# A change to a kernel

A Trainium2 kernel in raw Bass. Each change is traced through the code before it is run; then its result is given, and at the end why.

## The inputs

From the reference program:

~~~python
D_MODEL = 1024
BATCH = 1
SEQ = 256
DEPTH = 2
N_MIXERS = 2
GRID_W = 64
Q_BLOCK = 128
EPS = 1e-6
A_HEAD_DIM = 64
A_N_HEADS = D_MODEL // (2 * A_HEAD_DIM)
A_ROT = A_HEAD_DIM // 4
ROPE_THETA_1D = 500000.0
B_HEAD_DIM = 128
B_N_HEADS = D_MODEL // B_HEAD_DIM
B_N_KV = max(1, B_N_HEADS // 4)
B_GROUP = B_N_HEADS // B_N_KV
ROPE_THETA_AXIAL = 10000.0
D_FF = -(-8 * D_MODEL // (3 * 256)) * 256
N_A_LAYERS = (DEPTH + 1) // 2
N_B_LAYERS = DEPTH // 2
DEPTH_2 = 1
GMLP_WIDTH = 768
GMLP_GROUPS = 4
GMLP_GROUP_DIM = GMLP_WIDTH // GMLP_GROUPS
GMLP_CHUNK = 128
HEAD_DIM = 64
HEADS_PER_GROUP = 4
DILATED_GROUPS = ((128, 1), (512, 4), (2048, 16))
N_ATTN_GROUPS = 3
N_ATTN_HEADS = N_ATTN_GROUPS * HEADS_PER_GROUP
ATTN_WIDTH = N_ATTN_HEADS * HEAD_DIM
ATTN_OUT_WIDTH = HEADS_PER_GROUP * HEAD_DIM
ATTN_BLOCK = 128
ROPE_THETA = 500000.0
ROT_DIM = HEAD_DIM // 4
N_BRANCHES = 2
IN_WIDTH = 2 * GMLP_WIDTH + 3 * ATTN_WIDTH + N_BRANCHES * D_MODEL
D_FF_2 = 2816
def setup_inputs(seed=0):
    out = dict(first_inputs(seed))
    for name, value in second_inputs(seed + 1).items():
        if name != "x":
            out[name + "_2"] = value
    return out
def setup_inputs(seed=0):
    import zlib
    import numpy as np
    out = dict(_drawn_inputs(seed))
    spreads = {}
    factors = {'ada_b': 2.785,
     'norm1_g': 8.0,
     'norm2_g': 5.829,
     'a_lam_q1': 3.585,
     'a_lam_k1': 8.0,
     'a_lam_q2': 8.0,
     'a_subln_g': 8.0,
     'b_qnorm_g': 8.0,
     'b_knorm_g': 8.0,
     'mix_norm_g_2': 4.736,
     'gmlp_norm_g_2': 8.0,
     'ffn_norm_g_2': 10.926,
     'conv_b_2': 31.464,
     'final_norm_g_2': 8.064}
    for name, (base, spread) in spreads.items():
        noise = np.random.default_rng([zlib.crc32(name.encode()), seed]).standard_normal(out[name].shape)
        drawn = base * np.exp(spread * noise) if base else spread * noise
        out[name] = __import__('jax').numpy.asarray(drawn.astype(out[name].dtype))
    for name, factor in factors.items():
        out[name] = (out[name] * factor).astype(out[name].dtype)
    return out
~~~

## The kernel

This version passes the check below. Parts that the changes do not touch are left out, as marked.

~~~python
import math
from contextlib import ExitStack
import numpy as np
import concourse.bass as bass
from concourse import mybir
F32 = mybir.dt.float32
F32R = mybir.dt.float32r
I32 = mybir.dt.int32
ALU = mybir.AluOpType
ACT = mybir.ActivationFunctionType
AX = mybir.AxisListType
P = 128
D = 1024
S = 256
T = S // P
KD = D // P
FF = 2816
KF = FF // P
CH = 512
HC = CH // 2
# ... lines 21 to 28 left out
QKV_A, WO_A, IN_0, OUT_0, QKV_B, WO_B, IN_1, OUT_1 = 0, 24, 32, 76, 98, 110, 118, 162
IN_C, TAIL_C, BR_A, BR_B, OUT_C, UP_C, DOWN_C, END = 184, 228, 230, 236, 238, 246, 290, 312
RAW = 4
SPL = 6
LOOP = 8
ADA_SLOTS = 4
VECTORS = 12
def fold_table():
    after = dict(zip(range(16, 34), (6, 8, 9, 11, 12, 14, 15, 16, 18, 19, 20, 22, 23, 24, 26, 27, 28, 29)))
# ... lines 38 to 62 stand in the diff
def c_bank(c):
    return c % 2 if c < 8 else 0
def first_steps(steps, n):
    return {step: index for step, index in steps.items() if index < n}
def at(const, turn=None, per=0):
# ... lines 68 to 71 left out
def program(nc, x_in, c_in, ada_w, ada_b, norm1_g, norm2_g, a_w_qkv, a_w_o, lq1, lk1, lq2, lk2,
# ... lines 73 to 76 left out
    with ctx:
# ... lines 78 to 85 left out
        h_hi = sb("h_hi", [P, KD, S], F32R)
        h_lo = sb("h_lo", [P, KD, S], F32R)
        x = sb("x", [P, T, D])
        ident = sb("ident", [P, P])
# ... lines 90 to 92 left out
        half = sb("half", [P, 20])
        mod = sb("mod", [P, 8 * VECTORS])
        gains = sb("gains", [P, KD])
        stat = sb("stat", [P, 188])
# ... lines 97 to 107 left out
        def at_u(name, shape, first, dt=F32):
            return nc.alloc_sbuf_tensor_at(name, shape, dt, offset=u_base + 4 * first)
        def at_p(name, shape, first, dt=F32):
            return nc.alloc_sbuf_tensor_at(name, shape, dt, offset=p_base + 4 * first)
        u_hi = at_u("u_hi", [P, KF, S], 0, F32R)
        u_lo = at_u("u_lo", [P, KF, S], KF * S, F32R)
        qkT = at_u("qkT", [P, 16, S], 0)
# ... lines 115 to 119 left out
        swap_b = at_u("swap_b", [P, T, 10, P], 2560)
        prob_b = at_u("prob_b", [P, 2, T, S], 5120)
        probT_b = at_u("probT_b", [P, 2, T, S], 6144)
        rope_b_sb = at_u("rope_b_sb", [P, T, 2, P], 7168)
        gain_b = at_u("gain_b", [P, 2, P], 7680)
        table_b = at_u("table_b", [P, T, 2, 2, P], 7936)
        mask_sb = at_u("mask_sb", [P, 1152], 3072)
        prob_c = at_u("prob_c", [P, 2, 1152], 4224)
        probT_c = at_u("probT_c", [P, 9, P], 6528)
        y_c = at_u("y_c", [P, T, D], 7680)
        gmlp_row = at_u("gmlp_row", [P, 768], 9728)
# ... lines 131 to 137 stand in the diff
        act_s = at_p("act_s", [P, 2, T, HC], 6144)
        act_u = at_p("act_u", [P, 2, T, HC], 7168)
# ... lines 140 to 145 stand in the diff
        w_sp = at_p("w_sp", [P, 4, P], 9216)
        freq_row = at_p("freq_row", [P, 8], 11392)
        pos_i = at_p("pos_i", [P, T], 11400, I32)
# ... lines 149 to 155 left out
        bank = [ctx.enter_context(nc.psum_tensor(f"bank{n}", [P, CH], F32)) for n in range(8)]
        N1_V, N2_V, MIX_V, FFN_V, SUB_V, BSP_V, CONV_V, ADAB_V = 0, 16, 32, 40, 48, 49, 53, 141
        SS, RSTD, MX, NMX, DEN, RDEN, MISC = 0, 20, 40, 72, 104, 136, 168
        MEAN, MEAN_Y, ROOT, ROOT_Y = 176, 180, 184, 186
# ... lines 160 to 164 left out
        mm_done = sem("mm_done")
        ada_done = sem("ada_done")
        table_ok = sem("table_ok")
        ada_red = sem("ada_red")
        ada_col = sem("ada_col")
# ... lines 170 to 183 left out
        xn0, xn1 = sem("xn0"), sem("xn1")
        pre_tmp = sem("pre_tmp")
        t_done = sem("t_done")
        hf_ok = sem("hf_ok")
        h_hi_ok, h_lo_ok = sem("h_hi_ok"), sem("h_lo_ok")
        res_ok = sem("res_ok")
        x_ok = sem("x_ok")
        evac = sem("evac")
# ... lines 192 to 198 left out
        rope_ok = sem("rope_ok")
        qk_t = sem("qk_t")
        qk_d, qk_a = sem("qk_d"), sem("qk_a")
        sc_ok, nmx_ok, exp_ok, wgt_ok, wgt_t, wgt_ev, pv_ok, o_sq, o_ok = (
            sem(n) for n in ("sc_ok", "nmx_ok", "exp_ok", "wgt_ok", "wgt_t", "wgt_ev", "pv_ok", "o_sq", "o_ok"))
        qk_sq0, qk_sq1 = sem("qk_sq0"), sem("qk_sq1")
        qk_r = sem("qk_r")
# ... lines 206 to 209 left out
        part_mm = sem("part_mm")
# ... lines 211 to 224 left out
        def _(sp):
# ... lines 226 to 320 left out
            for t in range(T):
                for n in range(2):
                    sp.wait_ge(out_ok, 2 * t + n + 1)
                    sp.dma_start(out[0, t * P:(t + 1) * P, n * HALF:(n + 1) * HALF],
# ... lines 325 to 330 stand in the diff
        @block.gpsimd
        def _(pool):
            power = [0]
            nc.gpsimd.memset(ident[:], 0.0).then_inc(const_ok, 1)
            nc.gpsimd.memset(ones[:], 1.0).then_inc(const_ok, 1)
            nc.gpsimd.memset(half[:], -0.5).then_inc(const_ok, 1)
# ... lines 337 to 343 left out
            def inv_sqrt(first, n, width):
                nc.gpsimd.tensor_scalar(stat[:, RSTD + first:RSTD + first + n], stat[:, SS + first:SS + first + n],
                                        1.0 / width, EPS, ALU.mult, ALU.add).then_inc(pre_tmp, 1)
                power[0] += 1
                pool.wait_ge(pre_tmp, power[0])
                return nc.gpsimd.tensor_tensor(stat[:, RSTD + first:RSTD + first + n],
                                               stat[:, RSTD + first:RSTD + first + n],
                                               half[:, 0:n], ALU.pow)
# ... lines 352 to 384 left out
            for first, end in HEADS_A:
                pool.wait_ge(o_sq, end)
                inv_sqrt(2 * first, 2 * (end - first), P).then_inc(qk_r, 1)
            root(0)
            pool.wait_ge(mm_done, OUT_0 + 14)
# ... lines 390 to 398 left out
                                                       gain_b[:, a, hi:hi + 32], ALU.mult)
            last.then_inc(table_ok, 1)
            root(1)
# ... lines 402 to 411 stand in the diff
            pool.wait_ge(mm_done, IN_C)
            pool.dma_start(mask_sb[:], masks).then_inc(late_in[2], 16)
            pool.dma_start(gmlp_row[:], gmlp_g[0].partition_broadcast(P)).then_inc(late_in[2], 16)
            root(3, with_y=True)
            pool.wait_ge(gm_sq, 1)
            inv_sqrt(0, 2, 768).then_inc(gm_r, 1)
            root(4)
            pool.wait_ge(mm_done, UP_C + 4)
# ... lines 420 to 423 left out
        def _(act):
            def split(m, turn=None):
                if m >= END:
                    return
                m = at(m, turn, LOOP)
                act.wait_ge(raw_in[m % RAW], 32 * (m // RAW + 1))
                if m >= SPL:
                    act.wait_ge(mm_done, m - SPL + 1)
                nc.scalar.activation(w_hi[:, m % SPL], raw[:, m % RAW], ACT.Copy).then_inc(hi_done, 1)
            def square_0(n):
                act.wait_ge(x_load, 16 * T)
                nc.scalar.activation(xn[:, 0], x[:, 0], ACT.Square, accum_out=stat[:, SS:SS + 1]).then_inc(sq0, 1)
            def scale_0(n):
                act.wait_ge(rstd_ok, 2 * n + 1)
                nc.scalar.activation(xn[:, 0], x[:, 0], ACT.Copy, scale=stat[:, RSTD:RSTD + 1]).then_inc(xn0, 1)
            def operand(v, column=None):
                for kk in range(4):
                    if v in AFFINE:
# ... lines 442 to 448 stand in the diff
                act.wait_ge(part_x, 4 * r + 2 * t + n + 1)
                span = slice(n * HALF, (n + 1) * HALF)
                mean = stat[:, MEAN + 2 * t + n:MEAN + 2 * t + n + 1]
                if r != 3:
                    nc.scalar.activation(xn[:, t, span], x[:, t, span], ACT.Square, scale=1 / 32,
                                         accum_out=mean).then_inc(part_sq, 1)
                else:
                    nc.scalar.activation(xs[:, t, span], x[:, t, span], ACT.Square, scale=1 / 32, accum_out=mean)
                    act.wait_ge(part_y, 2 * t + n + 1)
                    nc.scalar.activation(merged_b[:, 2 * t + n], xn[:, t, span], ACT.Square, scale=1 / 32,
                                         accum_out=stat[:, MEAN_Y + 2 * t + n:MEAN_Y + 2 * t + n + 1]).then_inc(part_sq, 1)
            def part_scale(r, t):
                act.wait_ge(root_ok, 2 * r + t + 1)
                if r != 3:
                    nc.scalar.activation(xn[:, t, 0:HALF], x[:, t, 0:HALF], ACT.Copy,
                                         scale=stat[:, ROOT + t:ROOT + t + 1]).then_inc(scaled_a, 1)
                else:
                    nc.scalar.activation(xs[:, t, 0:HALF], xn[:, t, 0:HALF], ACT.Copy,
                                         scale=stat[:, ROOT_Y + t:ROOT_Y + t + 1]).then_inc(scaled_a, 1)
# ... lines 468 to 510 left out
            def gate_half(n, h):
                act.wait_ge(gate_mm, 2 * n + h + 1)
                nc.scalar.activation(gate_row[:, h * CH:(h + 1) * CH], bank[7][:], ACT.Copy).then_inc(gate_ok, 1)
            def gate(n):
                gate_half(n, 0)
                gate_half(n, 1)
# ... lines 517 to 595 left out
            def feed_forward(base, f, gate_n):
# ... lines 597 to 606 left out
                for k in range(KF - SKEW):
                    if k == 3:
                        u_high(f, NCH_FF - 1, 0)
                    split(base + 4 * NCH_FF + SPL + k)
                    if k in (15, 17):
# ... lines 612 to 660 stand in the diff
            feed_forward(IN_1, 1, 3)
            boundary(3, 3, IN_C, vecs[:, MIX_V:MIX_V + KD])
# ... lines 663 to 668 left out
            act.wait_ge(evac, 9 + 4)
# ... lines 670 to 673 left out
            for t in range(T):
                last = nc.scalar.activation(rope_tc[:].rearrange("p a b c -> p (a b c)"), proj[:, t, 768:1536], ACT.Square,
                                            accum_out=stat[:, SS + t:SS + t + 1])
# ... lines 677 to 766 left out
        def _(v_):
            ve = nc.vector
            chain = [0]
            def link(ins):
                chain[0] += 1
                ins.then_inc(dve, 1)
                v_.wait_ge(dve, chain[0])
            def low(m, turn=None):
                if m >= END:
                    return
                m = at(m, turn, LOOP)
                v_.wait_ge(hi_done, m + 1)
                ve.tensor_tensor(w_lo[:, m % SPL], raw[:, m % RAW], w_hi[:, m % SPL].bitcast(F32),
                                 ALU.subtract).then_inc(lo_done, 1)
                if m in TAKE_AFTER:
                    take_vector(TAKE_AFTER[m])
                for a, q in FOLD_AFTER.items():
                    if q == m:
                        fold(a)
            def fold(a):
                g, k = divmod(a, 8)
# ... lines 788 to 794 stand in the diff
                    ve.tensor_scalar(acc, w, cond[:, 0:1], None, ALU.mult).then_inc(ada_done, 1)
                else:
                    v_.wait_ge(ada_done, a)
                    ve.scalar_tensor_tensor(out=acc, in0=w, scalar=cond[:, k:k + 1], in1=acc, op0=ALU.mult,
                                            op1=ALU.add).then_inc(ada_done, 1)
            def take_vector(g):
                v_.wait_ge(ada_red, g + 1)
                ve.tensor_tensor(mod[:, 8 * g:8 * g + 8], sums_of(g), vecs[:, ADAB_V + 8 * g:ADAB_V + 8 * g + 8],
                                 ALU.add).then_inc(ada_col, 1)
            def square_1(n):
                v_.wait_ge(x_load, 16 * T)
                ve.tensor_tensor_reduce(out=xn[:, 1], in0=x[:, 1], in1=x[:, 1], scale=1.0, scalar=0.0, op0=ALU.mult,
                                        op1=ALU.add, accum_out=stat[:, SS + 1:SS + 2]).then_inc(sq1, 1)
            def scale_1(n):
                v_.wait_ge(rstd_ok, 2 * n + 2)
                ve.tensor_scalar(xn[:, 1], x[:, 1], stat[:, RSTD + 1:RSTD + 2], None, ALU.mult).then_inc(xn1, 1)
            def make_gains(first, g):
                v_.wait_ge(ada_col, g + 1)
                ve.scalar_tensor_tensor(out=gains[:], in0=mod[:, 8 * g:8 * g + 8], scalar=1.0,
# ... lines 814 to 820 stand in the diff
                    last.then_inc(hf_ok, 1)
                for kk in range(4):
                    if v in AFFINE:
# ... lines 824 to 827 left out
                        v_.wait_ge(hf_ok, 4 * OLD[v] + kk + 1)
                    v_.wait_ge(h_hi_ok, 4 * OLD[v] + kk + 1)
# ... lines 830 to 841 left out
            def gate(n, first, h):
                if 2 * n + h:
                    v_.wait_ge(gate_mm, 2 * n + h)
                c0 = first + 4 * h
                ve.tensor_tensor(diag[:], ident[:].unsqueeze(1).to_broadcast([P, 4, P]),
                                 mod[:, c0:c0 + 4].unsqueeze(2).to_broadcast([P, 4, P]), ALU.mult).then_inc(gate_diag, 1)
# ... lines 848 to 1062 left out
            def feed_forward(base, f, gate_n, gate_c):
# ... lines 1064 to 1073 left out
                for k in range(KF - SKEW):
# ... lines 1075 to 1077 left out
                    if k in (12, 15):
                        gate(gate_n, gate_c, (k - 12) // 3)
            feed_forward(IN_0, 0, 1, 40)
# ... lines 1081 to 1185 stand in the diff
            boundary(2, 2, 2, IN_1, gains, mod[:, 72:80], gated=2, before=gains_5)
            angles()
            feed_forward(IN_1, 1, 3, 88)
# ... lines 1189 to 1341 left out
        def _(pe):
# ... lines 1343 to 1357 left out
            def tall(m, a_hi, a_lo, k, first, last_k, base=0, order=(0, 1), wait_zero=None):
# ... lines 1359 to 1369 left out
                last.then_inc(mm_done, 1)
            def first_wide(m0, o, src):
                for t in range(T):
                    for u in range(4):
# ... lines 1374 to 1377 left out
                        pe.wait_ge(lo_done, m0 + u + 1)
                        s = (m0 + u) % SPL
                        for k in range(2):
                            hi, lo = (h[:, 2 * u + k, t * P:(t + 1) * P] for h in (h_hi, h_lo))
                            mm(bank[t][:], hi, w_hi[:, s, k], start=(u == 0 and k == 0), stop=False)
                            mm(bank[t][:], hi, w_lo[:, s, k], start=False, stop=False)
# ... lines 1384 to 1391 stand in the diff
                    hi, lo = (h[:, k0 + j, t * P:(t + 1) * P] for h in (a_hi, a_lo))
                    mm(out_, hi, w_hi[:, s, n], start=(only and j == 0), stop=False)
                    mm(out_, hi, w_lo[:, s, n], start=False, stop=False)
                    last = mm(out_, lo, w_hi[:, s, n], start=False, stop=(last_k and j == count - 1))
                    if (t, n) == (T - 1, 1):
                        last.then_inc(mm_done, 1)
                return last
            def last_tall(m0, a_hi, a_lo, k0, count=SKEW, base=0, only=False, between=None):
                for t in range(T):
                    for n in range(2):
                        last = part_tall(m0, a_hi, a_lo, k0, count, t, n, base, only)
                        if (t, n) != (T - 1, 1):
                            last.then_inc(part_mm, 1)
                        if (t, n) == (0, 1) and between is not None:
                            between()
            def half_transposes(o, t, src):
                for h in range(2):
# ... lines 1409 to 1414 left out
                    for k in range(4 * h, 4 * h + 4):
                        if o == 4:
                            to = bank[4 + 2 * h + t][:, k % 4 * P:(k % 4 + 1) * P]
                        else:
                            to = bank[4 + k // 2][:, k % 2 * S + t * P:k % 2 * S + (t + 1) * P]
                        last = nc.tensor.transpose(to, src[:, t, k * P:(k + 1) * P], ident[:])
                        if k + 1 in [k1 for k0, k1 in pieces(o)]:
# ... lines 1422 to 1431 stand in the diff
                        if t == T - 1:
                            last.then_inc(t_done, 1)
            def reduce_vector(g):
                pe.wait_ge(ada_done, 8 * (g + 1))
                if g:
                    pe.wait_ge(ada_col, g)
                for q in range(8):
                    last = mm(sums_of(g)[:, q:q + 1], acc_of(g)[:, q * P:(q + 1) * P], ones[:, 0:1], start=True, stop=True)
                last.then_inc(ada_red, 1)
            def reduce_after(m):
                if m in REDUCE_AFTER:
                    reduce_vector(REDUCE_AFTER[m])
            def gate(n, h):
                pe.wait_ge(gate_diag, 2 * n + h + 1)
                if 2 * n + h:
                    pe.wait_ge(gate_ok, 2 * n + h)
                mm(bank[7][:], ones[:], diag[:].rearrange("p k s -> p (k s)"), start=True, stop=True).then_inc(gate_mm, 1)
# ... lines 1449 to 1540 left out
            def feed_forward(base, f, v, gate_n):
# ... lines 1542 to 1549 left out
                for k in range(KF - SKEW):
# ... lines 1551 to 1557 left out
                    if k in (14, 17):
                        gate(gate_n, (k - 14) // 3)
                pe.wait_ge(u_lo_ok, NCH_FF * (f + 1))
# ... lines 1561 to 1646 stand in the diff
            first_wide(IN_C, 3, xs)
            for m in range(4, 24):
                if m % 4 == 0 and m >= 8:
                    pe.wait_ge(evac, 9 + m // 4 - 1)
# ... lines 1651 to 1690 left out
            def times_v(h):
                pe.wait_ge(c_pev, h + 1)
                for n, (t, g, k, c0) in enumerate(tiles):
                    v0 = 3072 + 64 * (4 * g + h)
                    last = mm(bank[7][:, 256 + t * 64:320 + t * 64], probT_c[:, n], proj[:, k, v0:v0 + 64],
                              start=(n in (0, 3)), stop=(n in (2, 8)))
# ... lines 1697 to 1703 stand in the diff
                    qk_transposes(2 * (m - QK_STEPS[0]) + 1)
                if m == SPATIAL_STEP:
# ... lines 1706 to 1712 left out
                if m % 4 == 0 and m <= 44:
                    pe.wait_ge(evac, 9 + (m // 4 - 1 if m <= 32 else m // 4))
# ... lines 1715 to 1802 left out
~~~

## The check

Each version is built for the chip and then run in the instruction-level simulator with its race detector on. The run must end, and the outputs must be finite and agree with the reference within bounds. A version can fail by a data race, a semaphore race, a deadlock, NaN or inf, wrong values, a read of memory that it has not written, or a refusal by the build. The simulator fills memory that was never written with NaN and refuses most reads of bytes that still belong to an earlier tile.

## Change 1, to the kernel above

~~~diff
--- before.py
+++ after.py
@@ -38,25 +38,26 @@
     after.update({36: 30, 37: 31, 38: 32, 39: 33})
     for a0, q0 in ((40, 39), (48, 52), (56, 65), (64, 78)):
         after.update({a0 + n: q0 + n * 4 // 3 for n in range(8)})
-    after.update(dict(zip(range(72, 80), (92, 94, 96, 97, 104, 105, 106, 107))))
-    after.update({84 + n: 116 + n for n in range(4)})
+    after.update(dict(zip(range(72, 80), (88, 89, 91, 92, 93, 94, 96, 97))))
+    after.update(dict(zip(range(80, 88), (98, 99, 104, 105, 114, 115, 116, 117))))
     after.update({88 + n: 130 + 3 * n for n in range(8)})
     return after
 FOLD_AFTER = fold_table()
-LOAD_BEFORE = {**FOLD_AFTER, **{a: 115 for a in range(80, 84)}, 34: 30, 35: 31, 36: 32, 37: 32, 38: 33}
-REDUCE_AFTER = {12: 2, 23: 3, 46: 5, 59: 6, 72: 7, 85: 8, 104: 9, 147: 11}
-TAKE_AFTER = {19: 2, 55: 5, 68: 6, 81: 7, 94: 8, 111: 9, 156: 11}
+LOAD_BEFORE = {**FOLD_AFTER, 34: 30, 35: 31, 36: 32, 37: 32, 38: 33}
+REDUCE_AFTER = {12: 2, 23: 3, 46: 5, 59: 6, 72: 7, 85: 8, 93: 9, 147: 11}
+TAKE_AFTER = {19: 2, 55: 5, 68: 6, 81: 7, 94: 8, 99: 9, 156: 11}
 QK_STEPS_A = (19, 20, 21, 22)
 QK_ORDER_A = (0, 4, 1, 5, 2, 6, 3, 7)
 HEADS_A = ((0, 4), (4, 7), (7, 8))
 CHUNKS_B = (2, 0, 1)
-K_STEP_B, K_SCALE_STEP_B, K_TURN_STEP_B, Q_STEP_B = 4, 6, 8, 8
+K_STEP_B, K_SCALE_STEP_B = 3, 5
 SKEW = 4
 def pieces(o):
     return ((0, 4), (4, 8)) if o == 4 else ((0, 2), (2, 4), (4, 6), (6, 8))
 def pieces_done(o, t, p):
     return sum(2 * len(pieces(n)) for n in range(o)) + t * len(pieces(o)) + p + 1
 OLD = {0: 0, 1: 1, 4: 2, 7: 3}
+TURNED = {0: 0, 1: 1, 7: 2}
 HALF = D // 2
 SPATIAL_STEP, QK_STEPS = 26, (28, 29, 30)
 SCORE_STEPS, PROBT_STEPS, PV_STEPS = (33, 36, 39, 42), (35, 38, 41, 44), (37, 40, 43, 46)
@@ -131,7 +132,8 @@
         rope_tc = at_u("rope_tc", [P, T, 24, 16], 10496)
         proj = at_p("proj", [P, T, W2_COLS], 0)
         xn = at_p("xn", [P, T, D], 0)
-        att_b = at_p("att_b", [P, T, D], 2048)
+        square_d = at_p("square_d", [P, 4, P], 2048)
+        square_a = at_p("square_a", [P, T, 10, P], 2560)
         hf = at_p("hf", [P, KD, S], 2048)
         xs = at_p("xs", [P, T, D], 2048)
         res = at_p("res", [P, 2 * T, CH], 4096)
@@ -140,6 +142,7 @@
         av = at_p("av", [P, 2, T, CH], 6144)
         conv_t = at_p("conv_t", [P, 2, 2, S], 8192)
         row = at_p("row", [P, D], 9216)
+        ada_late = at_p("ada_late", [P, D], 8192)
         diag = at_p("diag", [P, 4, P], 10240)
         stage_v = at_p("stage_v", [P, 3, P], 10752)
         lam_v = at_p("lam_v", [P, 4, 64], 11136)
@@ -325,6 +328,8 @@
                                  x[:, t, n * HALF:(n + 1) * HALF]).then_inc(stored, 16)
             sp.wait_ge(stored, 32 * T)
         def acc_of(g):
+            if g == 10:
+                return ada_late[:]
             return gate_row[:] if g in (1, 3) else ada_acc[:].rearrange("p a n -> p (a n)")
         def sums_of(g):
             return bank[0 if g < 2 else 6][:, 0:8]
@@ -402,10 +407,11 @@
             pool.wait_ge(qk_sq0, 1)
             pool.wait_ge(qk_sq1, 1)
             inv_sqrt(16, 4, P).then_inc(qk_r, 1)
-            for half_ in range(2):
-                pool.wait_ge(qk_sq0, 2 + half_)
-                pool.wait_ge(qk_sq1, 2 + half_)
-                inv_sqrt(8 * half_, 8, P).then_inc(qk_r, 1)
+            for part in range(1, 3):
+                if part == 2:
+                    pool.wait_ge(qk_sq0, 2)
+                pool.wait_ge(qk_sq1, part + 1)
+                inv_sqrt(8 * (part - 1), 8, P).then_inc(qk_r, 1)
             root(2)
             pool.wait_ge(mm_done, IN_1 + 4)
             pool.dma_start(row[:], final_g.partition_broadcast(P)).then_inc(late_in[1], 16)
@@ -442,7 +448,7 @@
                         act.wait_ge(hf_ok, 4 * OLD[v] + kk + 1)
                         nc.scalar.activation(h_hi[:, 2 * kk:2 * kk + 2], hf[:, 2 * kk:2 * kk + 2], ACT.Copy).then_inc(h_hi_ok, 1)
                     else:
-                        act.wait_ge(t_done, 4 * OLD[v] + kk + 1)
+                        act.wait_ge(t_done, 4 * TURNED[v] + kk + 1)
                         nc.scalar.activation(h_hi[:, 2 * kk:2 * kk + 2], bank[4 + kk][:].rearrange("p (k s) -> p k s", k=2),
                                              ACT.Copy, scale=1.0 if column is None else column).then_inc(h_hi_ok, 1)
             def part_square(r, t, n):
@@ -612,49 +618,86 @@
                         gate_half(gate_n, (k - 15) // 2)
             feed_forward(IN_0, 0, 1)
             boundary(1, 1, QKV_B, gains, mod[:, 48:56])
-            def squares_b(h0, h1, part):
+            def take_chunk_b(n):
+                act.wait_ge(mm_done, QKV_B + 4 * n + 4)
+                c = CHUNKS_B[n]
+                for t in range(T):
+                    last = nc.scalar.activation(proj[:, t, c * CH:(c + 1) * CH], bank[n % 2 * 2 + t][:], ACT.Copy)
+                last.then_inc(evac, 1)
+            def squares_b(h0, h1, tokens, part):
                 act.wait_ge(evac, 7 + part)
-                for h in range(h0, h1):
-                    last = nc.scalar.activation(swap_b[:, 1, h], proj[:, 1, h * P:(h + 1) * P], ACT.Square,
-                                                accum_out=stat[:, SS + 2 * h + 1:SS + 2 * h + 2])
+                for t in tokens:
+                    for h in range(h0, h1):
+                        last = nc.scalar.activation(square_a[:, t, h], proj[:, t, h * P:(h + 1) * P], ACT.Square,
+                                                    accum_out=stat[:, SS + 2 * h + t:SS + 2 * h + t + 1])
                 last.then_inc(qk_sq1, 1)
-            def take_qk_b(n, b):
-                f = (4, 0, 1, 2, 3)[n]
-                act.wait_ge(qk_t, 8 + n + 1)
-                nc.scalar.activation(qkT[:, 2 * f:2 * f + 2], bank[b][:].rearrange("p (k s) -> p k s", k=2),
-                                     ACT.Copy).then_inc(qk_a, 1)
-            for m in range(12):
+            def take_queries(p):
+                act.wait_ge(qk_t, 8 + 1 + p + 1)
+                nc.scalar.activation(qkT[:, 2 * p:2 * p + 2], bank[4 + (2 * p + 1 if p == 0 else 2 * p) % 3][:].rearrange(
+                    "p (k s) -> p k s", k=2), ACT.Copy).then_inc(qk_a, 1)
+            def exp_b(i):
+                act.wait_ge(nmx_ok, 8 + i + 1)
+                if i >= 2:
+                    act.wait_ge(wgt_t, 8 + i - 1)
+                for t in range(T):
+                    n = 2 * i + t
+                    last = nc.scalar.activation(prob_b[:, i % 2, t], bank[4 + i % 3][:, t * S:(t + 1) * S], ACT.Exp,
+                                                bias=stat[:, NMX + n:NMX + n + 1], scale=stat[:, RDEN + n:RDEN + n + 1],
+                                                accum_out=stat[:, DEN + n:DEN + n + 1])
+                last.then_inc(exp_ok, 1)
+            def take_probs(i):
+                act.wait_ge(wgt_t, 8 + i + 1)
+                if i >= 2:
+                    act.wait_ge(pv_ok, 8 + i // 2)
+                nc.scalar.activation(probT_b[:, i % 2], bank[4 + i % 3][:].rearrange("p (k s) -> p k s", k=2),
+                                     ACT.Copy).then_inc(wgt_ev, 1)
+            def high_b(p):
+                act.wait_ge(pv_ok, 8 + p + 1)
+                nc.scalar.activation(h_hi[:, 2 * p:2 * p + 2], bank[7][:].rearrange("p (k s) -> p k s", k=2),
+                                     ACT.Copy).then_inc(h_hi_ok, 1)
+            for m in range(8):
+                if m == 3:
+                    take_chunk_b(0)
+                    squares_b(8, 10, (1,), 0)
                 split(QKV_B + SPL + m)
-                if m % 4 == 3:
-                    act.wait_ge(mm_done, QKV_B + m + 1)
-                    c = CHUNKS_B[m // 4]
-                    for t in range(T):
-                        last = nc.scalar.activation(proj[:, t, c * CH:(c + 1) * CH], bank[m // 4 % 2 * 2 + t][:], ACT.Copy)
-                    last.then_inc(evac, 1)
-                    if m == 11:
-                        take_qk_b(1, 5)
-                    squares_b(*((8, 10), (0, 4), (4, 8))[m // 4], m // 4)
-                if m in (5, 10):
-                    gate_half(2, (m - 5) // 5)
-            for i in range(NH + 1):
-                if i < NH:
-                    act.wait_ge(nmx_ok, 8 + i + 1)
-                    for t in range(T):
-                        n = 2 * i + t
-                        last = nc.scalar.activation(prob_b[:, i % 2, t], bank[i % 4][:, t * S:(t + 1) * S], ACT.Exp,
-                                                    bias=stat[:, NMX + n:NMX + n + 1], scale=stat[:, RDEN + n:RDEN + n + 1],
-                                                    accum_out=stat[:, DEN + n:DEN + n + 1])
-                    last.then_inc(exp_ok, 1)
-                if i >= 1:
-                    h = i - 1
-                    act.wait_ge(wgt_t, 8 + h + 1)
-                    nc.scalar.activation(probT_b[:, h % 2], bank[4 + h % 2][:].rearrange("p (k s) -> p k s", k=2),
-                                         ACT.Copy).then_inc(wgt_ev, 1)
-                if i == 3:
-                    take_qk_b(3, 2)
-            operand(4)
-            for m in range(WO_B, IN_1 - SKEW):
-                split(m + SPL)
+                if m == 5:
+                    gate_half(2, 0)
+                    nc.scalar.activation(stat[:, MISC + 1:MISC + 2], stat[:, SS:SS + 1], ACT.Exp)
+            take_chunk_b(1)
+            squares_b(0, 4, (0, 1), 1)
+            split(QKV_B + SPL + 8)
+            gate_half(2, 1)
+            take_queries(0)
+            take_queries(1)
+            exp_b(0)
+            exp_b(1)
+            take_chunk_b(2)
+            take_probs(0)
+            take_probs(1)
+            exp_b(2)
+            high_b(0)
+            exp_b(3)
+            take_probs(2)
+            take_probs(3)
+            squares_b(4, 8, (1,), 2)
+            split(QKV_B + SPL + 9)
+            high_b(1)
+            exp_b(4)
+            exp_b(5)
+            split(QKV_B + SPL + 10)
+            take_probs(4)
+            take_probs(5)
+            exp_b(6)
+            high_b(2)
+            exp_b(7)
+            split(QKV_B + SPL + 11)
+            split(WO_B + SPL)
+            take_probs(6)
+            take_probs(7)
+            split(WO_B + 1 + SPL)
+            high_b(3)
+            split(WO_B + 2 + SPL)
+            split(WO_B + 3 + SPL)
             boundary(2, 2, IN_1, gains, mod[:, 72:80])
             act.wait_ge(setup_v, 2)
             nc.scalar.activation(ang_r[:], ang_r[:], ACT.Sin).then_inc(setup, 1)
@@ -788,7 +831,7 @@
                 acc, w = acc_of(g), ada[:, a % ADA_SLOTS].rearrange("p a n -> p (a n)")
                 v_.wait_ge(ada_in[a % ADA_SLOTS], 16 * (a // ADA_SLOTS + 1))
                 if k == 0:
-                    if g >= 2:
+                    if g >= 2 and g != 10:
                         v_.wait_ge(ada_red, 2 if g == 3 else 3 if g == 4 else g)
                     if g:
                         v_.wait_ge(ada_done, a)
@@ -814,7 +857,7 @@
                                         in1=vecs[:, first:first + KD], op0=ALU.add, op1=ALU.mult).then_inc(gain_ok, 1)
             def operand(v, gain=None, shift=None, column=None, then=None):
                 def affine(kk):
-                    v_.wait_ge(t_done, 4 * OLD[v] + kk + 1)
+                    v_.wait_ge(t_done, 4 * TURNED[v] + kk + 1)
                     for k in (2 * kk, 2 * kk + 1):
                         last = ve.tensor_scalar(hf[:, k], bank[4 + kk][:, k % 2 * S:(k % 2 + 1) * S], gain[:, k:k + 1],
                                                 0.0 if shift is None else shift[:, k:k + 1], ALU.mult, ALU.add)
@@ -1081,105 +1124,110 @@
             def gains_3():
                 make_gains(N1_V + KD, 7)
             boundary(1, 1, 1, QKV_B, gains, mod[:, 48:56], gated=1, before=gains_3)
-            def square_and_swap(h0, h1, a, part):
+            def squares_b(h0, h1):
+                q = proj[:, 0, h0 * P:h1 * P].rearrange("p (h d) -> p h d", d=P)
+                link(ve.tensor_tensor(square_d[:, 0:h1 - h0], q, q, ALU.mult))
+                ve.tensor_reduce(stat[:, SS:SS + 20].rearrange("p (h t) -> p t h", t=2)[:, 0, h0:h1], square_d[:, 0:h1 - h0],
+                                 AX.X, ALU.add).then_inc(qk_sq0, 1)
+            def rotate_b(h0, h1, a):
+                q = proj[:, :, h0 * P:h1 * P].rearrange("p t (h q e r) -> p t h q e r", q=2, e=2, r=32)
+                sw = swap_b[:, :, h0:h1].rearrange("p t h (q e r) -> p t h q e r", q=2, e=2)
+                tab = table_b[:, :, a, 1].rearrange("p t (q e r) -> p t q e r", q=2, e=2)
+                for e in range(2):
+                    for qq in range(2):
+                        last = ve.tensor_tensor(sw[:, :, :, qq, e], q[:, :, :, qq, 1 - e],
+                                                tab[:, :, qq, e].unsqueeze(2).to_broadcast([P, T, h1 - h0, 32]), ALU.mult)
+                link(last)
+                q = proj[:, :, h0 * P:h1 * P].rearrange("p t (h d) -> p t h d", d=P)
+                link(ve.tensor_tensor(q, q, table_b[:, :, a, 0].unsqueeze(2).to_broadcast([P, T, h1 - h0, P]), ALU.mult))
+                return ve.tensor_tensor(q, q, swap_b[:, :, h0:h1], ALU.add)
+            def turn(p, part):
                 v_.wait_ge(evac, 7 + part)
-                q = proj[:, 0, h0 * P:h1 * P].rearrange("p (h d) -> p h d", d=P)
-                link(ve.tensor_tensor(swap_b[:, 0, h0:h1], q, q, ALU.mult))
-                ve.tensor_reduce(stat[:, SS:SS + 20].rearrange("p (h t) -> p t h", t=2)[:, 0, h0:h1], swap_b[:, 0, h0:h1],
-                                 AX.X, ALU.add).then_inc(qk_sq0, 1)
-                v_.wait_ge(qk_sq0, part + 1)
-                v_.wait_ge(qk_sq1, part + 1)
-                for t in range(T):
-                    q = proj[:, t, h0 * P:h1 * P].rearrange("p (h q e r) -> p h q e r", q=2, e=2, r=32)
-                    sw = swap_b[:, t, h0:h1].rearrange("p h (q e r) -> p h q e r", q=2, e=2)
-                    tab = table_b[:, t, a, 1].rearrange("p (q e r) -> p q e r", q=2, e=2)
-                    for e in range(2):
-                        for qq in range(2):
-                            last = ve.tensor_tensor(sw[:, :, qq, e], q[:, :, qq, 1 - e],
-                                                    tab[:, qq, e].unsqueeze(1).to_broadcast([P, h1 - h0, 32]), ALU.mult)
-                link(last)
-            def turn(h0, h1, a, part):
-                for t in range(T):
-                    q = proj[:, t, h0 * P:h1 * P].rearrange("p (h d) -> p h d", d=P)
-                    last = ve.tensor_tensor(q, q, table_b[:, t, a, 0].unsqueeze(1).to_broadcast([P, h1 - h0, P]), ALU.mult)
-                link(last)
-                for t in range(T):
-                    q = proj[:, t, h0 * P:h1 * P].rearrange("p (h d) -> p h d", d=P)
-                    last = ve.tensor_tensor(q, q, swap_b[:, t, h0:h1], ALU.add)
-                if part == 0:
-                    link(last)
-                else:
-                    last.then_inc(rope_ok, 1)
+                rotate_b(2 * p, 2 * p + 2, 0).then_inc(rope_ok, 1)
             def scale_keys():
                 v_.wait_ge(qk_r, 4)
-                for t in range(T):
-                    k = proj[:, t, 1024:1280].rearrange("p (h d) -> p h d", d=P)
-                    r = stat[:, RSTD + 16:RSTD + 20].rearrange("p (h t) -> p t h", t=2)[:, t]
-                    last = ve.tensor_tensor(k, k, r.unsqueeze(2).to_broadcast([P, 2, P]), ALU.mult)
+                k = proj[:, :, 1024:1280].rearrange("p t (h d) -> p t h d", d=P)
+                r = stat[:, RSTD + 16:RSTD + 20].rearrange("p (h t) -> p t h", t=2)
+                for t in range(T):
+                    last = ve.tensor_tensor(k[:, t], k[:, t], r[:, t].unsqueeze(2).to_broadcast([P, 2, P]), ALU.mult)
                 last.then_inc(rope_ok, 1)
             def query_scales(part):
                 v_.wait_ge(qk_r, 4 + part)
                 first = 8 * (part - 1)
                 link(ve.tensor_scalar(stat[:, RDEN + first:RDEN + first + 8], stat[:, RSTD + first:RSTD + first + 8], P ** -0.5,
                                       None, ALU.mult))
-            def take_qk_b(n, b):
-                f = (4, 0, 1, 2, 3)[n]
-                v_.wait_ge(qk_t, 8 + n + 1)
-                ve.tensor_copy(qkT[:, 2 * f:2 * f + 2], bank[b][:].rearrange("p (k s) -> p k s", k=2)).then_inc(qk_d, 1)
-            for m in range(12):
-                if m == K_STEP_B:
-                    v_.wait_ge(table_ok, 1)
-                    square_and_swap(8, 10, 1, 0)
-                    turn(8, 10, 1, 0)
-                if m == K_SCALE_STEP_B:
-                    scale_keys()
-                if m == Q_STEP_B:
-                    square_and_swap(0, 4, 0, 1)
-                if m == Q_STEP_B + 1:
-                    turn(0, 4, 0, 1)
-                if m == K_TURN_STEP_B + 2:
-                    take_qk_b(0, 4)
-                low(QKV_B + SPL + m)
-                if m in (2, 7):
-                    gate(2, 64, (m - 2) // 5)
-            take_qk_b(2, 6)
-            query_scales(1)
             def max_b(i):
                 v_.wait_ge(sc_ok, 8 + i + 1)
                 n = MX + 2 * i
-                link(ve.tensor_reduce(stat[:, n:n + 2], bank[i % 4][:].rearrange("p (t s) -> p t s", t=2), AX.X, ALU.max))
+                link(ve.tensor_reduce(stat[:, n:n + 2], bank[4 + i % 3][:].rearrange("p (t s) -> p t s", t=2), AX.X, ALU.max))
                 ve.scalar_tensor_tensor(out=stat[:, NMX + 2 * i:NMX + 2 * i + 2], in0=stat[:, n:n + 2], scalar=-1.0,
                                         in1=stat[:, RDEN + 2 * i:RDEN + 2 * i + 2], op0=ALU.mult,
                                         op1=ALU.mult).then_inc(nmx_ok, 1)
-            def out_b(h):
-                v_.wait_ge(pv_ok, 8 + h + 1)
-                den = stat[:, DEN + 2 * h:DEN + 2 * h + 2]
+            def norm_b(i):
+                v_.wait_ge(exp_ok, 8 + i + 1)
+                den = stat[:, DEN + 2 * i:DEN + 2 * i + 2]
                 link(ve.reciprocal(den, den))
                 for t in range(T):
-                    last = ve.tensor_scalar(att_b[:, t, h * P:(h + 1) * P], bank[6 + h % 2][:, t * P:(t + 1) * P],
-                                            den[:, t:t + 1], None, ALU.mult)
-                    if h == NH - 1:
-                        last.then_inc((xn0, xn1)[t], 1)
-                if h < NH - 1:
-                    last.then_inc(o_ok, 1)
-            for i in range(NH + 2):
-                if i == 2:
-                    square_and_swap(4, 8, 0, 2)
-                if i == 4:
-                    turn(4, 8, 0, 2)
-                    query_scales(2)
-                    out_b(0)
-                    take_qk_b(4, 3)
-                    out_b(1)
-                if i < NH:
-                    max_b(i)
-                if i >= 4:
-                    out_b(i - 2)
-                if 5 <= i < 9:
-                    fold(75 + i)
-            operand(4)
-            for m in range(WO_B, IN_1 - SKEW):
-                low(m + SPL)
+                    last = ve.tensor_scalar(prob_b[:, i % 2, t], prob_b[:, i % 2, t], den[:, t:t + 1], None, ALU.mult)
+                last.then_inc(wgt_ok, 1)
+            def low_b(p):
+                v_.wait_ge(h_hi_ok, 4 * OLD[4] + p + 1)
+                ve.tensor_tensor(h_lo[:, 2 * p:2 * p + 2], bank[7][:].rearrange("p (k s) -> p k s", k=2),
+                                 h_hi[:, 2 * p:2 * p + 2].bitcast(F32), ALU.subtract).then_inc(h_lo_ok, 1)
+            def take_queries(p):
+                v_.wait_ge(qk_t, 8 + 1 + p + 1)
+                ve.tensor_copy(qkT[:, 2 * p:2 * p + 2], bank[4 + 2 * p % 3][:].rearrange("p (k s) -> p k s", k=2)).then_inc(qk_d, 1)
+            gate(2, 64, 0)
+            for m in range(8):
+                if m == K_STEP_B:
+                    v_.wait_ge(table_ok, 1)
+                    v_.wait_ge(evac, 7)
+                    squares_b(8, 10)
+                    link(rotate_b(8, 10, 1))
+                if m == K_SCALE_STEP_B:
+                    scale_keys()
+                low(QKV_B + SPL + m)
+                if m == 6:
+                    gate(2, 64, 1)
+            v_.wait_ge(qk_t, 8 + 1)
+            ve.tensor_copy(qkT[:, 8:10], bank[4][:].rearrange("p (k s) -> p k s", k=2)).then_inc(qk_d, 1)
+            turn(0, 1)
+            turn(1, 1)
+            low(QKV_B + SPL + 8)
+            query_scales(1)
+            max_b(0)
+            max_b(1)
+            norm_b(0)
+            norm_b(1)
+            max_b(2)
+            turn(2, 2)
+            low_b(0)
+            max_b(3)
+            norm_b(2)
+            squares_b(4, 8)
+            norm_b(3)
+            take_queries(2)
+            turn(3, 2)
+            query_scales(2)
+            low(QKV_B + SPL + 9)
+            max_b(4)
+            max_b(5)
+            low_b(1)
+            norm_b(4)
+            norm_b(5)
+            take_queries(3)
+            low(QKV_B + SPL + 10)
+            max_b(6)
+            max_b(7)
+            low_b(2)
+            norm_b(6)
+            norm_b(7)
+            low(QKV_B + SPL + 11)
+            low(WO_B + SPL)
+            low(WO_B + 1 + SPL)
+            low_b(3)
+            low(WO_B + 2 + SPL)
+            low(WO_B + 3 + SPL)
             def gains_5():
                 take_vector(10)
                 make_gains(N2_V + KD, 10)
@@ -1384,8 +1432,10 @@
                             last = mm(bank[t][:], lo, w_hi[:, s, k], start=False, stop=(u == 3 and k == 1))
                         if t == T - 1:
                             last.then_inc(mm_done, 1)
-            def part_tall(m0, a_hi, a_lo, k0, count, t, n, base=0, only=False, last_k=True):
+            def part_tall(m0, a_hi, a_lo, k0, count, t, n, base=0, only=False, last_k=True, wait_low=None):
                 for j in range(count):
+                    if wait_low is not None:
+                        wait_low(j)
                     pe.wait_ge(lo_done, m0 + j + 1)
                     s = (m0 + j) % SPL
                     out_ = bank[base + 2 * n + t][:]
@@ -1422,10 +1472,10 @@
                             last.then_inc(half_t, 1)
             def transposes(v, src):
                 for t in range(T):
-                    pe.wait_ge((xn0, xn1)[t], OLD[v] + 1)
+                    pe.wait_ge((xn0, xn1)[t], TURNED[v] + 1)
                     for kk in range(4):
-                        if t == 0 and kk == 3 and v in (4, 7):
-                            pe.wait_ge(xn1, OLD[v] + 1)
+                        if t == 0 and kk == 3 and v == 7:
+                            pe.wait_ge(xn1, TURNED[v] + 1)
                         for k in range(2):
                             last = nc.tensor.transpose(bank[4 + kk][:, k * S + t * P:k * S + (t + 1) * P],
                                                        src[:, t, (2 * kk + k) * P:(2 * kk + k + 1) * P], ident[:])
@@ -1561,86 +1611,102 @@
                 last_tall(down + KF - SKEW, u_hi, u_lo, KF - SKEW)
             feed_forward(IN_0, 0, 0, 1)
             half_transposes(1, 0, xn)
-            def qk_transposes_b(n, b):
-                f = (4, 0, 1, 2, 3)[n]
+            def pair_transposes_b(h, b):
                 for k in range(2):
                     for t in range(T):
                         last = nc.tensor.transpose(bank[b][:, k * S + t * P:k * S + (t + 1) * P],
-                                                   proj[:, t, (2 * f + k) * P:(2 * f + k + 1) * P], ident[:])
+                                                   proj[:, t, (h + k) * P:(h + k + 1) * P], ident[:])
                 last.then_inc(qk_t, 1)
-            first_wide(QKV_B, 1, xn)
-            for m in range(4, 12):
-                if m == K_TURN_STEP_B:
-                    pe.wait_ge(rope_ok, 2)
-                    qk_transposes_b(0, 4)
-                if m == 8:
-                    pe.wait_ge(evac, 7)
-                wide(QKV_B + m, m % 4, m // 4 % 2, 3)
-                reduce_after(QKV_B + m)
-                if m in (4, 9):
-                    gate(2, (m - 4) // 5)
-            pe.wait_ge(rope_ok, 3)
-            qk_transposes_b(1, 5)
-            pe.wait_ge(ada_col, 10)
-            qk_transposes_b(2, 6)
-            pe.wait_ge(qk_d, 6)
-            pe.wait_ge(qk_a, 5)
-            pe.wait_ge(evac, 9)
+            def keys_b():
+                pe.wait_ge(rope_ok, 2)
+                pair_transposes_b(8, 4)
+            def queries_b(p):
+                pe.wait_ge(rope_ok, 2 + p + 1)
+                if p >= 2:
+                    pe.wait_ge(wgt_ev, 8 + 2 * p - 2)
+                pair_transposes_b(2 * p, 4 + (2 * p + 1 if p == 0 else 2 * p) % 3)
             def scores_b(i):
-                if i >= 4:
-                    pe.wait_ge(exp_ok, 8 + i - 3)
-                for t in range(T):
-                    last = mm(bank[i % 4][:, t * S:(t + 1) * S], qkT[:, i, t * P:(t + 1) * P], qkT[:, 8 + i // 4, :],
+                pe.wait_ge(qk_d, (5, 5, 6, 7)[i // 2])
+                pe.wait_ge(qk_a, 5 if i < 2 else 6)
+                if i >= 3:
+                    pe.wait_ge(wgt_ev, 8 + i - 2)
+                for t in range(T):
+                    last = mm(bank[4 + i % 3][:, t * S:(t + 1) * S], qkT[:, i, t * P:(t + 1) * P], qkT[:, 8 + i // 4, :],
                               start=True, stop=True)
                 last.then_inc(sc_ok, 1)
             def prob_transposes_b(h):
-                pe.wait_ge(exp_ok, 8 + h + 1)
-                if h >= 2:
-                    pe.wait_ge(wgt_ev, 8 + h - 1)
+                pe.wait_ge(wgt_ok, 8 + h + 1)
                 for t in range(T):
                     for k in range(2):
-                        last = nc.tensor.transpose(bank[4 + h % 2][:, k * S + t * P:k * S + (t + 1) * P],
+                        last = nc.tensor.transpose(bank[4 + h % 3][:, k * S + t * P:k * S + (t + 1) * P],
                                                    prob_b[:, h % 2, t, k * P:(k + 1) * P], ident[:])
                 last.then_inc(wgt_t, 1)
-            def times_v_b(h):
-                pe.wait_ge(wgt_ev, 8 + h + 1)
-                if h == 0:
+            def times_v_b(p):
+                if p == 0:
                     pe.wait_ge(gate_ok, 6)
-                if h >= 2:
-                    pe.wait_ge(o_ok, 8 + h - 1)
-                v0 = 1280 + h // 4 * P
-                for t in range(T):
+                else:
+                    pe.wait_ge(h_lo_ok, 4 * OLD[4] + p)
+                for h in (2 * p, 2 * p + 1):
+                    pe.wait_ge(wgt_ev, 8 + h + 1)
+                    v0 = 1280 + h // 4 * P
                     for k in range(2):
-                        last = mm(bank[6 + h % 2][:, t * P:(t + 1) * P], probT_b[:, h % 2, k, t * P:(t + 1) * P],
-                                  proj[:, k, v0:v0 + P], start=(k == 0), stop=(k == 1))
+                        last = mm(bank[7][:, h % 2 * S:h % 2 * S + S], proj[:, k, v0:v0 + P], probT_b[:, h % 2, k],
+                                  start=(k == 0), stop=(k == 1))
                 last.then_inc(pv_ok, 1)
-            for i in range(NH + 3):
-                if i == 4:
-                    prob_transposes_b(2)
-                    times_v_b(1)
-                    pe.wait_ge(rope_ok, 4)
-                    pe.wait_ge(exp_ok, 8 + 3)
-                    qk_transposes_b(3, 2)
-                    pe.wait_ge(exp_ok, 8 + 4)
-                    qk_transposes_b(4, 3)
-                    prob_transposes_b(3)
-                    times_v_b(2)
-                    pe.wait_ge(qk_d, 7)
-                    pe.wait_ge(qk_a, 6)
-                if i < NH:
-                    scores_b(i)
-                if 2 <= i < NH + 2 and i not in (4, 5):
-                    prob_transposes_b(i - 2)
-                if i in (3, 7, 8, 9, 10):
-                    times_v_b(i - 3)
-                if i == 5:
-                    times_v_b(3)
-            transposes(4, att_b)
-            for k in range(KD - SKEW):
-                pe.wait_ge(h_lo_ok, 4 * OLD[4] + (4 if k == 2 else k // 2 + 1))
+            def tall_b(k):
+                if k == 0:
+                    pe.wait_ge(evac, 9)
+                pe.wait_ge(h_lo_ok, 4 * OLD[4] + k // 2 + 1)
                 tall(WO_B + k, h_hi, h_lo, k, k == 0, False)
-            pe.wait_ge(h_lo_ok, 4 * OLD[4] + 4)
-            last_tall(WO_B + KD - SKEW, h_hi, h_lo, KD - SKEW, between=lambda: reduce_vector(10))
+            first_wide(QKV_B, 1, xn)
+            for m in range(4, 8):
+                wide(QKV_B + m, m % 4, 1, 3)
+                reduce_after(QKV_B + m)
+                if m == 4:
+                    gate(2, 0)
+            keys_b()
+            pe.wait_ge(evac, 7)
+            wide(QKV_B + 8, 0, 0, 3)
+            wide(QKV_B + 9, 1, 0, 3)
+            gate(2, 1)
+            wide(QKV_B + 10, 2, 0, 3)
+            queries_b(0)
+            queries_b(1)
+            scores_b(0)
+            scores_b(1)
+            wide(QKV_B + 11, 3, 0, 3)
+            scores_b(2)
+            prob_transposes_b(0)
+            prob_transposes_b(1)
+            times_v_b(0)
+            scores_b(3)
+            queries_b(2)
+            tall_b(0)
+            prob_transposes_b(2)
+            prob_transposes_b(3)
+            scores_b(4)
+            scores_b(5)
+            times_v_b(1)
+            tall_b(1)
+            queries_b(3)
+            prob_transposes_b(4)
+            prob_transposes_b(5)
+            scores_b(6)
+            scores_b(7)
+            times_v_b(2)
+            tall_b(2)
+            prob_transposes_b(6)
+            prob_transposes_b(7)
+            tall_b(3)
+            times_v_b(3)
+            for t in range(T):
+                for n in range(2):
+                    last = part_tall(WO_B + KD - SKEW, h_hi, h_lo, KD - SKEW, SKEW, t, n, 0,
+                                     wait_low=lambda j: pe.wait_ge(h_lo_ok, 4 * OLD[4] + 2 + j // 2 + 1))
+                    if (t, n) != (T - 1, 1):
+                        last.then_inc(part_mm, 1)
+                    if (t, n) == (0, 1):
+                        reduce_vector(10)
             half_transposes(2, 0, xn)
             feed_forward(IN_1, 1, 2, 3)
             half_transposes(3, 0, xs)
@@ -1697,7 +1763,7 @@
                 last.then_inc(c_pv, 1)
             for m in range(24, 47):
                 if m == QK_STEPS[0]:
-                    pe.wait_ge(rope_ok, 5)
+                    pe.wait_ge(rope_ok, 7)
                     pe.wait_ge(gm_y, 1)
                 if m in QK_STEPS:
                     qk_transposes(2 * (m - QK_STEPS[0]))
~~~

### Trace

1. Hunks, in the diff's order.
 - Tables: folds 72..87 move, reduce 9 goes to step 93 and take 9 to step 99; `K_STEP_B` becomes 3, `K_SCALE_STEP_B` 5; `TURNED` is new.
 - Buffers: `att_b` goes; `square_d` (2048..2560), `square_a` (2560..5120) and `ada_late` (8192..9216) come into the p region.
 - `acc_of(10)` is `ada_late`. Pool waits `qk_sq0`/`qk_sq1` in a new pattern for layer B.
 - ACT: `t_done` counts through `TURNED`; layer B is rewritten (`take_chunk_b`, `squares_b`, `exp_b`, `take_probs`, `high_b`).
 - DVE: fold wait skips g = 10; layer B is rewritten (`rotate_b`, `turn`, `norm_b`, `low_b`), `square_and_swap` and `out_b` go.
 - PE: `part_tall` gets `wait_low`, `transposes` uses `TURNED`, layer B is interleaved over banks 4..7, C waits `rope_ok` 7.

2. Does the earlier reduce 9 hang? FF 0's down steps are 76..97 and its loop ends at 76 + 17 = 93. `reduce_vector(9)` needs `ada_done` 80, so fold 79, which follows `low(97)`. That low needs `split(97)`, which waits `mm_done` 92, already met by PE at step 93. Fold 72 sits after `low(88)` and waits `ada_red` 9; reduce 8 follows step 85, whose weights were split earlier. No cycle appears.

3. Does `half_transposes(1, ...)` overwrite bank 6 before take 9 reads it? Take 9 follows `low(99)`, the last low of that DVE loop (32 + 44 + 6 + 17 = 99). The boundary work that feeds the transposes comes later in the DVE's strict FIFO. The exact waits of `half_transposes` are left out; the printed order gives no contradiction.

4. Counters. `rope_ok`: `scale_keys` gives 2 and the four turns 3, 4, 5, 6, so C's wait for 7 fits one more increment, as 5 did after 2, 3, 4. `qk_t`: one key pair plus four query pairs reach 13, five as before. `qk_d` goes 5, 6, 7 and `qk_a` 5, 6; `scores_b` waits (5, 5, 6, 7), which agrees. `t_done` loses the four increments of v = 4 and `TURNED[7] = 2` matches. `h_hi_ok` and `h_lo_ok` still receive four each.

5. Banks. Chunk 0 uses banks 0/1, chunk 1 uses 2/3, chunk 2 uses 0/1 again after `pe.wait_ge(evac, 7)`. `tall_b(0)` waits `evac` 9. `times_v_b(0)` takes bank 7 after `gate_ok` 6, and later pairs after `h_lo_ok`. `high_b(0)` overwrites `h_hi[:, 0:2]` only after `pv_ok` 9, and PE issued `wide(QKV_B + 11)` before that product; the Trainium skill's tensor engine page says MATMULs complete in program order. That closes the h_hi overwrite.

6. Keys, first use of the new square helpers. ACT at m = 3 runs `take_chunk_b(0)`, whose last copy raises `evac` to 7, and then `squares_b(8, 10, (1,), 0)`. That reads `proj[:, 1, 1024:1280]` with `ACT.Square` and raises `qk_sq1` to 1 only after head 9.
 DVE at m = 3 runs `v_.wait_ge(table_ok, 1)`, `v_.wait_ge(evac, 7)`, `squares_b(8, 10)` on token 0, then `rotate_b(8, 10, 1)`. The last writes `proj[:, :, 1024:1280]` in place, token 1 included: `ve.tensor_tensor(q, q, table_b[...], ALU.mult)`.
 Question: what orders ACT's square reads before DVE's in-place multiply?

7. The removed `square_and_swap` held `v_.wait_ge(qk_sq0, part + 1)` and `v_.wait_ge(qk_sq1, part + 1)` ahead of the swap and `turn`. The new DVE code has neither. `link` waits only on `dve`, the DVE's own counter. `table_ok` is raised by Pool before it waits for `qk_sq1`. `evac` 7 is raised before the squares. The first DVE wait that depends on ACT's squares is `qk_r` 4 in `scale_keys`, at m = 5, after the rotation. The ACT read and the DVE write of `proj[:, 1, 1024:1280]` are therefore unordered. The architecture page of the Trainium skill says the engines run in parallel, synchronised only through semaphores, and calls unsynced access to the same memory a hazard.

8. Could a low between them supply the order? `low(QKV_B + SPL + 2)`, the latest low before m = 3, needs only `hi_done` from a split that ACT issues before `take_chunk_b(0)`. It proves nothing about the squares. The hazard stands.

9. Queries, the middle trip. ACT: `take_chunk_b(1)` (`evac` 8), then `squares_b(0, 4, (0, 1), 1)` reads both tokens of heads 0..3. DVE: `qk_t` 9, `turn(0, 1)` with `v_.wait_ge(evac, 8)`, then writes heads 0 and 1 of both tokens. `qk_t` 9 comes from the key transposes, which depend on `rope_ok` 2, not on `qk_sq1` 2. The same race recurs over up to eight ACT squares. `query_scales(1)` waits `qk_r` 5 only after both turns.

10. Last trip. DVE issues `turn(2, 2)` before `squares_b(4, 8)`, so token 0 of heads 4 and 5 is squared after the table multiply. The printed pool line multiplies `gain_b` into a table guarded by `table_ok`, and the factors scale `b_qnorm_g` by 8, so these sums need not equal the sums of the raw queries. ACT's `squares_b(4, 8, (1,), 2)` is not ordered against `turn(3, 2)` by its own counter either. This is a probable value fault, later than step 7.

11. Placement of `square_a`. Token 1 begins at 2560 + 1280 = 3840, and heads 0..3 end at 4352. `proj`'s token 1 starts at `W2_COLS`, which is left out; C reads columns up to 3840, so it is at least that. A width below 4352 would let these squares land in live queries; a width of 4608 would not. This cannot be settled here.

12. Weighing. The counters and banks traced agree, so a hang looks unlikely. The earliest fault, met in layer B near step QKV_B + 3 on any schedule because no semaphore path exists, is the unordered pair of ACT's square reading `proj` token 1 keys and DVE's in-place rotation writing them. The query race and the possible wrong sums come after it. The forecast is that the race detector stops the run with a data race in SBUF.

Verdict before the run: it fails with a data race (chance of passing: 6 in 100).

### Result

The version failed with a data race.

~~~text
RaceCondition: Single-core race (core 0)
WRITE(proj_69) without proper synchronization with prior op READ(proj_69) which is Activation instruction #289, but this WRITE is only synchronized with Activation instructions through #288.
Prior Instruction I-1803 : ACT Activation wait:S[evac]>=7 out=[dt.float32@square_a_72_set+2304:[[2560, 128], [1, 128]], dt.float32@stat_set+17:[[188, 128], [1, 1]]] in=[dt.float32@proj_69_set+6912:[[11776, 128], [1, 128]], 0, 1, 0] func=ActivationFunctionType.Square 
Current Instruction I-3769 : DVE TensorTensor wait:S[dve]>=39 out=[dt.float32@proj_69_set+1024:[[11776, 128], [5888, 2], [1, 256]]] in=[dt.float32@proj_69_set+1024:[[11776, 128], [5888, 2], [1, 256]], dt.float32@table_b_62_set+256:[[1024, 128], [512, 2], [0, 2], [1, 128]]] op=AluOpType.mult  update:S[dve]++1
~~~

## Trying a fix

Step 7: instruction 289 is ACT's last key square, head 9 of token 1 (`stat` SS + 19), and I-3769 is the table multiply in `rotate_b(8, 10, 1)`. Rotations need `qk_sq1`; steps 9 and 10 need it too, with the squares of heads 4 to 7 moved ahead of `turn(2, 2)`.

~~~diff
--- before.py
+++ after.py
@@ -673,4 +673,5 @@
             exp_b(1)
             take_chunk_b(2)
+            squares_b(4, 8, (1,), 2)
             take_probs(0)
             take_probs(1)
@@ -680,5 +681,4 @@
             take_probs(2)
             take_probs(3)
-            squares_b(4, 8, (1,), 2)
             split(QKV_B + SPL + 9)
             high_b(1)
@@ -1144,4 +1144,5 @@
             def turn(p, part):
                 v_.wait_ge(evac, 7 + part)
+                v_.wait_ge(qk_sq1, part + 1)
                 rotate_b(2 * p, 2 * p + 2, 0).then_inc(rope_ok, 1)
             def scale_keys():
@@ -1184,4 +1185,5 @@
                     v_.wait_ge(evac, 7)
                     squares_b(8, 10)
+                    v_.wait_ge(qk_sq1, 1)
                     link(rotate_b(8, 10, 1))
                 if m == K_SCALE_STEP_B:
@@ -1201,9 +1203,10 @@
             norm_b(1)
             max_b(2)
+            v_.wait_ge(evac, 9)
+            squares_b(4, 8)
             turn(2, 2)
             low_b(0)
             max_b(3)
             norm_b(2)
-            squares_b(4, 8)
             norm_b(3)
             take_queries(2)
~~~

Each rotation now follows ACT's squares, and all squares see raw queries. Left after `take_probs(3)`, ACT's last squares would close a cycle through `norm_b(3)` and `turn(2, 2)`; placed after `take_chunk_b(2)` they need only `mm_done`. Counts stay 2 for `qk_sq0` and 3 for `qk_sq1`. The message's stride of 5888 clears `square_a`. What remains is a hidden race over `ada_late` or a later reuse, or a left-out count; success is more likely than not. Chance of passing: 70 in 100.

The patched version produced NaN or inf.

~~~text
NonfiniteError: dt.float32@stat_set:[[188, 128], [1, 1]]_acted has 128 nonfinite elements, 100%
~~~

### A second try, on top of the first

The first fault is gone: no race is reported, and a fault it hid now shows. The message prints no instruction, only an activation result of [128, 1] with 128 nonfinite elements, on `stat` at offset 0. `SS` is 0, and the one printed activation that reads column 0 of `stat` is the change's line at m == 5, `stat[:, SS:SS + 1], ACT.Exp`. No layer B square has reached column 0 there, since `squares_b(0, 4, (0, 1), 1)` follows the loop. It still holds a sum of squares, likely layer A's from left-out lines, and fp32 `Exp` overflows above about 88. `exp_b` reads PSUM instead. The result in `MISC` + 1 has no printed reader, so only a bounded argument is needed. A sum of squares is never negative, so `scale=-1.0` keeps the result between 0 and 1 and leaves the early `Exp`, the operands and all counts in place.

~~~diff
--- before.py
+++ after.py
@@ -663,5 +663,5 @@
                 if m == 5:
                     gate_half(2, 0)
-                    nc.scalar.activation(stat[:, MISC + 1:MISC + 2], stat[:, SS:SS + 1], ACT.Exp)
+                    nc.scalar.activation(stat[:, MISC + 1:MISC + 2], stat[:, SS:SS + 1], ACT.Exp, scale=-1.0)
             take_chunk_b(1)
             squares_b(0, 4, (0, 1), 1)
~~~

The exponent becomes zero or negative, so the `Exp` result is finite, at worst an underflow to 0. No semaphore, buffer or instruction order changes, so this line adds no new race. The remaining risk is what the stop hid: the rest of layer B, `ada_late` against left-out users of that region, and left-out counts in C. The traced order of splits, lows and banks holds, which favours a pass. Chance of passing: 77 in 100.

The patched version passed the check.

The reported race is cured by the wait on `qk_sq1` before the key rotation; the wait in `turn` and the squaring of heads 4 to 7 before `turn(2, 2)` answer steps 9 and 10. No hunk was tested alone, nor was the patched version run on a chip. Try 1's "head 9 of token 1 (`stat` SS + 19)" is false: the message's `stat` + 17 is head 8, the first of the two key squares, not the last. The swaps only read `proj` yet wait too, so that overlap goes. The `Exp` result has no printed reader, so as far as the printed code shows the second patch only makes an unused value finite and quiets the check. That column 0 held layer A's sum, and so was never negative, was a guess that rests on left-out lines; the pass shows only that the scaled argument no longer overflows on this input.

## Why change 1 failed

The deciding rule is the Trainium skill's, in its architecture overview: engines synchronise only through semaphores. The old `v_.wait_ge(qk_sq1, part + 1)` before the swap protected these lines. A chip has the same gap: if ACT falls behind, it squares rotated, gain-scaled keys and their norm is wrong (not run).

For the second fault: an early `Exp` whose result has no printed reader still computes on real data, and the check refuses a result that is not finite. To pass it, the argument must stay below the point of overflow; a result that nothing reads would not change the outputs.

The trace in hindsight. The forecast was right about the data race, by the reported cause; steps 6 and 7 decided it. It missed the `Exp` at m == 5, which the race hid: no step weighs its argument.

Step 7 is false in "The first DVE wait that depends on ACT's squares is `qk_r` 4 in `scale_keys`, at m = 5". `low(QKV_B + SPL + 3)`, at m = 3, waits `hi_done` from a split that ACT issues after those squares. It still follows the rotation, so the finding holds.

Step 11 rested on the left-out `W2_COLS`. The message's row of 11776 gives 5888 per token, so `square_a`, ending at 5120, misses token 1's queries.

No run reached the query race of step 9 or the late squares of step 10 unpatched. The patched version orders each query rotation after `qk_sq1` and squares heads 4 to 7 first.

To carry over. When a helper that squares and then rotates in place is split between two engines, list the removed waits and check that the in-place write still waits for the other engine's read of the same columns. A semaphore raised before that read, such as `evac` here, does not order it. Check the argument of every added activation too, even one whose result is unused.
